# A change to a kernel

A Trainium2 kernel in Tile for eight cores. Each change is traced through the code before it is run; then its result is given, and at the end why.

## The inputs

From the reference program:

~~~python
D_MODEL = 2048
BATCH = 1
SEQ = 512
DEPTH = 1
D_MIX = D_MODEL
D_CONV = D_MIX // 2
CONV_WIDTH = 3
N_HEADS = 8
HEAD_DIM = 128
D_ATTN = N_HEADS * HEAD_DIM
N_KV_HEADS = 2
GQA_GROUP = N_HEADS // N_KV_HEADS
D_KV = N_KV_HEADS * HEAD_DIM
N_BRANCH = 3
CMP_LEN = 32
CMP_STRIDE = 16
CMP_HIDDEN = 256
SLC_LEN = 64
N_SLC = 16
WINDOW = 512
Q_BLOCK = 128
ROPE_THETA = 10000.0
D_FF = 4 * D_MODEL
EPS = 1e-6
FORCE_BONUS = 1e4
D_IN = 3 * D_CONV + D_ATTN + 2 * N_BRANCH * D_KV + N_BRANCH * N_HEADS
kernel_name = "hybrid_shortconv_nsa_adaln_block"
_drawn_inputs = setup_float32
def setup_float32(seed: int = 0) -> dict:
    key = jax.random.key(0)
    ks = jax.random.split(key, 24)
    f32 = jnp.float32
    def nrm(k, shape, s):
        return jax.random.normal(k, shape, f32) * s
    L = DEPTH
    return {
        "x": nrm(ks[0], (BATCH, SEQ, D_MODEL), 1.0),
        "c": nrm(ks[1], (BATCH, D_MODEL), 1.0),
        "w_ada": nrm(ks[2], (L, D_MODEL, 6 * D_MODEL), 0.5 * D_MODEL ** -0.5),
        "b_ada": nrm(ks[3], (L, 6 * D_MODEL), 0.02),
        "norm1_g": 1.0 + nrm(ks[4], (L, D_MODEL), 0.02),
        "w_in": nrm(ks[5], (L, D_MODEL, D_IN), D_MODEL ** -0.5),
        "conv_w": nrm(ks[6], (L, CONV_WIDTH, D_CONV), CONV_WIDTH ** -0.5),
        "conv_b": nrm(ks[7], (L, D_CONV), 0.02),
        "cmp_pe_k": nrm(ks[8], (L, CMP_LEN, HEAD_DIM), 0.1),
        "cmp_pe_v": nrm(ks[9], (L, CMP_LEN, HEAD_DIM), 0.1),
        "cmp_w1_k": nrm(ks[10], (L, CMP_LEN * HEAD_DIM, CMP_HIDDEN), (CMP_LEN * HEAD_DIM) ** -0.5),
        "cmp_w2_k": nrm(ks[11], (L, CMP_HIDDEN, HEAD_DIM), CMP_HIDDEN ** -0.5),
        "cmp_w1_v": nrm(ks[12], (L, CMP_LEN * HEAD_DIM, CMP_HIDDEN), (CMP_LEN * HEAD_DIM) ** -0.5),
        "cmp_w2_v": nrm(ks[13], (L, CMP_HIDDEN, HEAD_DIM), CMP_HIDDEN ** -0.5),
        "gnorm_conv_g": 1.0 + nrm(ks[14], (L, D_CONV), 0.02),
        "gnorm_attn_g": 1.0 + nrm(ks[15], (L, D_ATTN), 0.02),
        "w_out": nrm(ks[16], (L, D_MIX, D_MODEL), D_MIX ** -0.5),
        "norm2_g": 1.0 + nrm(ks[17], (L, D_MODEL), 0.02),
        "w_ff1": nrm(ks[18], (L, D_MODEL, D_FF), D_MODEL ** -0.5),
        "w_ff2": nrm(ks[19], (L, D_FF, D_MODEL), D_FF ** -0.5),
        "normf_g": 1.0 + nrm(ks[20], (D_MODEL,), 0.02),
    }
def setup_float32(seed=0):
    import zlib
    import numpy as np
    out = dict(_drawn_inputs(seed))
    spreads = {}
    factors = {'norm1_g': 7.133,
     'conv_b': 191.53,
     'cmp_pe_k': 8.0,
     'cmp_pe_v': 13.234,
     'gnorm_conv_g': 112.316,
     'gnorm_attn_g': 109.901,
     'norm2_g': 18.091,
     'normf_g': 24.011}
    for name, (base, spread) in spreads.items():
        noise = np.random.default_rng([zlib.crc32(name.encode()), seed]).standard_normal(out[name].shape)
        drawn = base * np.exp(spread * noise) if base else spread * noise
        out[name] = __import__('jax').numpy.asarray(drawn.astype(out[name].dtype))
    for name, factor in factors.items():
        out[name] = (out[name] * factor).astype(out[name].dtype)
    return out
def setup_inputs():
    return {k: jnp.asarray(v).astype(jnp.bfloat16) for k, v in setup_float32(0).items()}
~~~

## The kernel

This version passes the check below. Parts that the changes do not touch are left out, as marked.

~~~python
import numpy as np
import ml_dtypes
import concourse.bass as bass
from concourse import mybir
BF = mybir.dt.bfloat16
F32 = mybir.dt.float32
FP = mybir.dt.float16
ALU = mybir.AluOpType
ACT = mybir.ActivationFunctionType
AX = mybir.AxisListType
EPS = 1e-6
ALL = [list(range(8))]
EIGHT = ("core_a", "core_b", "hbm")
def input_shard_spec():
    return {
        "norm1_g": (None, EIGHT),
        "norm2_g": (None, EIGHT),
        "conv_w": (None, None, EIGHT),
        "conv_b": (None, EIGHT),
        "gnorm_conv_g": (None, EIGHT),
        "gnorm_attn_g": (None, EIGHT),
        "normf_g": (EIGHT,),
# ... lines 23 to 47 left out
def kernel(tc, ins, outs):
    nc = tc.nc
    V, S, G, P, SP = nc.vector, nc.scalar, nc.gpsimd, nc.tensor, nc.sync
    out = outs[0]
    ET = mybir.EngineType
# ... lines 53 to 66 left out
    def spd(after=None, **kw):
        d = SP.dma_start(**kw)
        prev = after or (last[-1] if last else None)
        if prev is not None:
            tc.add_manual_dep(
                d.ins, prev.ins.name,
                mybir.DependencyInfo(mybir.DependencyClass.NoSync, mybir.DependencyReason.SCHED_ONLY),
                reason="issue order",
            )
        last.append(d)
        return d
    def wload(o, i, depth=3):
        ins_ = spd(out=o, in_=i)
        if len(chain) >= depth:
            tc.add_manual_dep(
                ins_.ins,
                chain[-depth].ins.name,
                mybir.DependencyInfo(mybir.DependencyClass.Sync, mybir.DependencyReason.DATA),
                reason="dma depth",
            )
        chain.append(ins_)
        return ins_
    def hold(load, until):
        tc.add_manual_dep(
            load.ins, until.ins.name,
            mybir.DependencyInfo(mybir.DependencyClass.Sync, mybir.DependencyReason.DATA),
            reason="exchange first",
        )
    pending = []
    def fill(ns):
        t = 0
        while pending and t < ns:
            try:
                t += next(pending[0])
            except StopIteration:
                pending.pop(0)
    def drain(gen):
        if gen in pending:
            while pending[0] is not gen:
                fill(1)
            while pending and pending[0] is gen:
                fill(1)
# ... lines 109 to 111 left out
        tc.manual_schedule(engines={ET.PE, ET.DVE, ET.Activation, ET.Pool}),
    ):
        def ps(tag, shape, dt=F32):
            n = {"mm": 2, "s": 3, "t": 2, "o": 1}[tag]
            return PS.tile(shape, dt, tag=tag, bufs=n, name="ps_" + tag)
        ident = K.tile([128, 128], BF, name="ident")
        idf = K.tile([128, 128], F32, name="idf")
        cc = K.tile([128, 2], F32, name="cc")
        mhalf = K.tile([128, 4], F32, name="mhalf")
        ones = K.tile([128, 1], BF, name="ones")
        epsb = K.tile([128, 1], F32, name="epsb")
        wff1 = K.tile([128, 16, 1024], BF, name="wff1")
        vec = K.tile([128, 40], F32, name="vec")
        xo = K.tile([128, 4, 256], BF, name="xo")
        g12 = K.tile([128, 2, 256], BF, name="g12")
        nfB = K.tile([128, 256], F32, name="nfB")
        m2 = K.tile([128, 4], F32, name="m2")
        e1 = K.tile([128, 8, 4], F32, name="e1")
        hb = K.tile([128, 4 * 8 * 259], BF, name="hb")
        hT = hb[:, 0:8192].bitcast(FP).rearrange("p (k t) -> p k t", k=16)
        h2T = hb[:].rearrange("p (c r f) -> p c r f", c=4, r=8)
        h2p = [K.tile([128, 259], BF, name=f"h2p{c}") for c in range(4)]
        x1b = [K.tile([128, 256], BF, name=f"x1b{c}") for c in range(4)]
        g2c = K.tile([128, 2], FP, name="g2c")
        sc = K.tile([128, 16], FP, name="sc")
        jk2 = K.tile([128, 256], BF, name="jk2")
# ... lines 138 to 142 left out
        def rsq(o, ss, scale, tmp, eng=V):
            eng.tensor_scalar(out=tmp, in0=ss, scalar1=scale, scalar2=EPS, op0=ALU.mult, op1=ALU.add)
            G.tensor_tensor(out=o, in0=tmp, in1=mhalf[:, 0 : o.shape[-1]], op=ALU.pow)
        with tc.sbuf_pool(name="early", bufs=1) as E, tc.sbuf_pool(name="wk", bufs=2) as W:
            tab = E.tile([128, 1280], FP, name="tab")
            msk = E.tile([128, 256], BF, name="msk")
# ... lines 149 to 152 left out
            ycA = [E.tile([128, 8, 258], BF, name=f"ycA{h}") for h in range(2)]
            yaA = [E.tile([128, 8, 129], BF, name=f"yaA{c}") for c in range(4)]
            wgA = E.tile([128, 8, 48], BF, name="wgA")
            kvA = E.tile([128, 8, 512], FP, name="kvA")
            hidA = E.tile([128, 8, 62], BF, name="hidA")
            gA = E.tile([128, 8, 3], F32, name="gA")
            xnA = E.tile([128, 4, 8, 256], FP, tag="b16", bufs=2, name="xnA")
# ... lines 160 to 166 left out
            sem = list(cc1.sems)
            def ag(o, i, pat="R p f -> S p R f", a2a=False):
                s = sem.pop(0)
                kw = dict(rearrange=pat) if a2a else dict(repeat=pat)
                inc = cc1.remote_dma_broadcast_einops(o, i, remote_sem=s, **kw)
                cc1.wait_inc(s, inc, acquire=[o])
            crow = E.tile([16, 128], BF, name="crow")
            rows1 = E.tile([15, 128], BF, name="rows1")
            V.memset(rows1[:], 1.0)
            sel = E.tile([15, 4], BF, name="sel")
            rowsP = E.tile([16, 128], BF, name="rowsP")
            rows3 = E.tile([10, 128], BF, name="rows3")
            ada1 = E.tile([128, 16, 2, 256], BF, tag="b16", bufs=2, name="ada")
            xs = E.tile([128, 2, 512], BF, name="xs")
            xnS = E.tile([128, 2, 512], FP, name="xnS")
            pairF = E.tile([128, 128], F32, name="pairF")
# ... lines 183 to 186 left out
            warm = E.tile([128, 4], F32, name="warm")
# ... lines 188 to 194 left out
            def f1load(mp, depth, khs=(0, 1)):
                for kh in khs:
                    wff1_.append(wload(
                        wff1[:, 8 * kh : 8 * kh + 8, 256 * mp : 256 * mp + 256],
                        f1src[:, 8 * kh : 8 * kh + 8, 256 * mp : 256 * mp + 256],
                        depth=depth,
                    ))
# ... lines 202 to 205 left out
            )
            def ada_load(t, js):
                ls_ = []
                for kh in range(2):
                    for n, j in js:
                        w_ = wload(
                            t[:, 8 * kh : 8 * kh + 8, n, :],
                            asrc[:, 8 * kh : 8 * kh + 8, j, bass.ds(pidS * 256, 256)],
                        )
                        ls_.append(w_)
                return ls_
            ada_load(ada1, [(0, 0), (1, 1)])
            wgp = E.tile([128, 2, 24], BF, name="wgp")
# ... lines 219 to 223 left out
            wkv = E.tile([128, 16, 256], BF, tag="w8", bufs=2, name="wkv")
# ... lines 225 to 229 left out
            wqc = [E.tile([128, 16, 128], BF, tag="wqc", bufs=4, name=f"wqc{n}") for n in range(4)]
# ... lines 231 to 235 left out
            def needs(inst, key):
                for d in cond_a[key]:
                    tc.add_manual_dep(
                        inst.ins, d.ins.name,
                        mybir.DependencyInfo(mybir.DependencyClass.Sync, mybir.DependencyReason.DATA),
                        reason="loaded under a condition",
                    )
            def either(key, out_, k_, v_):
                a_ = spd(out=out_, in_=k_, cond=isk)
                b_ = spd(after=last[-2], out=out_, in_=v_, cond=isv)
                cond_a.setdefault(key, []).append(a_)
                tc.declare_no_dep(b_.ins, a_.ins, reason="only one of the two runs")
            spd(out=msk[:], in_=d_msk[:, 0:256])
            either("pe", rowsP[:], ins["cmp_pe_k"][0, :, :], ins["cmp_pe_v"][0, :, :])
            cw1 = E.tile([128, 16, 256], BF, tag="w8", bufs=2, name="cw1")
            for kh in range(2):
                either(
                    "cw1",
                    cw1[:, 8 * kh : 8 * kh + 8, :],
                    *[
                        ins[nm][0, :, :].rearrange("(l p) n -> p l n", p=128)[:, 8 * kh : 8 * kh + 8, :]
                        for nm in ("cmp_w1_k", "cmp_w1_v")
                    ],
                )
            wb_ = []
            for n, off in ((1, 1024), (2, 2048)):
                for kh in range(2):
                    wb_.append(wload(
                        wqc[n][:, 8 * kh : 8 * kh + 8, :],
                        wsrc[:, 8 * kh : 8 * kh + 8, bass.ds(off + pidS * 128, 128)],
                    ))
            spd(out=rows3[0:2, :], in_=ins["norm2_g"][0, :].rearrange("(k p) -> k p", p=128))
            spd(out=rows3[2:5, :], in_=ins["conv_w"][0, :, :])
            spd(out=rows3[5:6, :], in_=ins["conv_b"][:, :])
            spd(out=rows3[6:7, :], in_=ins["gnorm_conv_g"][:, :])
            spd(out=rows3[7:8, :], in_=ins["gnorm_attn_g"][:, :])
            spd(out=rows3[8:10, :], in_=ins["normf_g"][:].rearrange("(k p) -> k p", p=128))
            for kh in range(2):
                wload(wqc[3][:, 8 * kh : 8 * kh + 8, :], wsrc[:, 8 * kh : 8 * kh + 8, bass.ds(pidS * 128, 128)])
            cw2 = E.tile([128, 2, 2, 128], BF, name="cw2")
            for n, nm in enumerate(("cmp_w2_k", "cmp_w2_v")):
                spd(out=cw2[:, n, :, :], in_=ins[nm][0, :, :].rearrange("(p t) n -> p t n", p=128))
            ada2 = E.tile([128, 16, 1, 256], BF, tag="b16", bufs=2, name="ada2")
            ada_load(ada2, [(0, 2)])
            wout = E.tile([128, 16, 256], BF, tag="w8", bufs=2, name="wout")
            wosrc = ins["w_out"][0, :, :].rearrange("(k p) n -> p k n", p=128)
            for kh in (1, 0):
                wload(wout[:, 8 * kh : 8 * kh + 8, :], wosrc[:, 8 * kh : 8 * kh + 8, :])
            spd(
                out=xo[:], in_=ins["x"][0, :, bass.ds(pidS * 256, 256)].rearrange("(c p) m -> p c m", p=128)
            )
            ada3 = E.tile([128, 16, 2, 256], BF, tag="b16", bufs=2, name="ada3")
            ada_load(ada3, [(0, 3), (1, 4)])
            f1load(0, 2)
            f1load(1, 4)
            f1load(2, 6)
            f1load(3, 6)
            def b_of(j):
                return vec[:, j : j + 7 : 6]
            def gemv(t, pg, ns=(0, 1), lhs=None, start=True):
                lhs = lhs or (lambda kt, n, h: t[:, kt, n, h * 128 : (h + 1) * 128])
# ... lines 297 to 309 left out
            def steps(g, n=1000):
                for _ in range(n):
                    if next(g, None) is None:
                        return
            jk = E.tile([128, 2, 512], BF, tag="jkz", name="jk")
            sab = E.tile([128, 2], F32, name="sab")
            rr = E.tile([128, 1], F32, name="rr")
            tmp1 = E.tile([128, 1], F32, name="tmp1")
# ... lines 318 to 323 left out
            def modulate(kt):
# ... lines 325 to 328 left out
                if kt % 4 == 3:
                    return S.activation(
                        dst, src, ACT.Identity, bias=e1[:, R, 2 + h : 3 + h], scale=e1[:, R, h : h + 1]
                    )
                else:
                    return V.tensor_scalar(
                        out=dst, in0=src, scalar1=e1[:, R, h : h + 1],
                        scalar2=e1[:, R, 2 + h : 3 + h], op0=ALU.mult, op1=ALU.add,
# ... lines 337 to 339 left out
            cT = E.tile([128, 16], F32, name="cT")
            V.tensor_copy(cT[:], pc[:])
            th = E.tile([128, 16], F32, name="th")
# ... lines 343 to 354 left out
            dg = E.tile([128, 128], FP, name="dg")
            V.tensor_scalar(out=dg[:], in0=ident[:], scalar1=rr[:], scalar2=None, op0=ALU.mult)
            for q in range(2):
                pt = ps("mm", [128, 4, 128])
# ... lines 359 to 368 left out
            def xpiece(g):
                ag(xnA[:, g, :, :], xnS[:, g % 2, 256 * (g // 2) : 256 * (g // 2) + 256])
# ... lines 371 to 375 left out
            e1p = E.tile([128, 4], F32, name="e1p")
# ... lines 377 to 398 left out
            ckv = E.tile([128, 512], FP, tag="c1", name="ckv")
            skv = E.tile([128, 512], FP, tag="c2", name="skv")
            V.tensor_scalar(out=ckv[:], in0=cosT, scalar1=cc[:, 0:1], scalar2=cc[:, 1:2], op0=ALU.mult, op1=ALU.add)
            V.tensor_scalar(out=skv[:], in0=sinT, scalar1=cc[:, 0:1], scalar2=None, op0=ALU.mult)
            def projg(w, pm, k0=0, k1=16):
                for kt in range(k0, k1):
                    P.matmul(pm[:], lhsT=w(kt), rhs=hT[:, kt, :], start=(kt == 0), stop=(kt == 15))
                    yield 263
            def rope1(pm, scale):
                u = W.tile([128, 512], FP, name="u")
                S.activation(u[:], pm[:], ACT.Copy, scale=scale)
                return u
            def rope2(u, co, si, dst):
                pr = ps("t", [128, 512])
                P.matmul(pr[:], lhsT=rotM, rhs=u[:], start=True, stop=True)
                a = W.tile([128, 512], FP, bufs=1, name="ra")
                b = W.tile([128, 512], FP, bufs=1, name="rb")
                V.tensor_tensor(out=a[:], in0=u[:], in1=co, op=ALU.mult)
                V.tensor_tensor(out=b[:], in0=pr[:], in1=si, op=ALU.mult)
                return V.tensor_tensor(out=dst, in0=a[:], in1=b[:], op=ALU.add)
            kvS = E.tile([128, 8, 512], FP, name="kvS")
            pm0 = ps("mm", [128, 512])
            pm1 = ps("mm", [128, 512])
# ... lines 422 to 431 left out
            pmq = ps("mm", [128, 512])
# ... lines 433 to 440 left out
            Gt = E.tile([128, 2, 2, 32], FP, name="Gt")
            G.memset(Gt[:], 0.0)
            kvc = E.tile([128, 3, 512], FP, name="kvc")
# ... lines 444 to 450 left out
            def vec2():
                pv3 = ps("t", [128, 10], BF)
                P.transpose(pv3[:], rows3[:], ident[0:10, 0:10])
                V.tensor_copy(vec[:, 14:24], pv3[:])
# ... lines 455 to 461 left out
            gS = E.tile([128, 8, 3], F32, name="gS")
            S.activation(gS[:].rearrange("p r n -> p (r n)"), pgt[:], ACT.Tanh, scale=0.5)
            ag(gA[:], gS[:], "R p S f -> S p R f", a2a=True)
            hidS = E.tile([128, 8, 62], BF, name="hidS")
            phs = []
            def hid_m(t):
                ph = ps("s", [128, 93])
                for l in range(16):
                    mm = P.matmul(
                        ph[:].rearrange("p (g j) -> p g j", g=3),
                        lhsT=cw1[:, l, t:256:2], rhs=kvc[:, :, l : l + 481 : 16],
                        start=(l == 0), stop=(l == 15),
                    )
                    if t == 0 and l == 0:
                        needs(mm, "cw1")
                phs.append(ph)
            def hid_v(t):
                ph = phs[t]
                pec = E.tile([128, 1], F32, name=f"pec{t}")
                V.tensor_copy(pec[:], ph[:, 62:63])
                for g in range(2):
                    V.tensor_scalar(
                        out=hidS[:, 4 * g : 4 * g + 4, 31 * t : 31 * t + 31],
                        in0=ph[:, 31 * g : 31 * g + 31].unsqueeze(1).to_broadcast([128, 4, 31]),
                        scalar1=pec[:], scalar2=None, op0=ALU.add,
                    )
            hid_m(0)
            qT = E.tile([128, 512], FP, name="qT")
# ... lines 490 to 492 left out
            gate = E.tile([128, 4, 3], F32, name="gate")
            hid_v(1)
            ag(hidA[:], hidS[:], "R p S f -> S p R f", a2a=True)
            ycp = E.tile([128, 2, 258], BF, name="ycp")
            cv = {}
            def conv():
                pm = ps("mm", [128, 512])
                yield from projg(lambda kt: wqc[1][:, kt, :], pm)
                cv["uc"] = E.tile([128, 512], BF, tag="c1", name="ucs")
                S.copy(cv["uc"][:], pm[:])
                pm = ps("mm", [128, 512])
                yield from projg(lambda kt: wqc[2][:, kt, :], pm)
                cv["h"] = pm
                pm = ps("mm", [128, 512])
                yield from projg(lambda kt: wqc[3][:, kt, :], pm)
                cv["b"] = pm
            def conv1():
                vpad = E.tile([128, 514], BF, tag="c2", name="vpad")
                G.memset(vpad[:, 0:2], 0.0)
                V.tensor_tensor(out=vpad[:, 2:514], in0=cv["h"][:], in1=cv["uc"][:], op=ALU.mult)
                z = E.tile([128, 512], F32, tag="jkz", name="z")
                S.activation(z[:], vpad[:, 2:514], ACT.Identity, bias=vec[:, 19:20], scale=vec[:, 18:19])
                cv["z"], cv["v"] = z, vpad
            def conv2():
                z, vpad = cv["z"], cv["v"]
                for k in (1, 0):
                    V.scalar_tensor_tensor(
                        out=z[:], in0=vpad[:, k : k + 512], scalar=vec[:, 16 + k : 17 + k], in1=z[:],
                        op0=ALU.mult, op1=ALU.add,
                    )
            def conv3():
                z = cv["z"]
                V.tensor_tensor(out=z[:], in0=cv["b"][:], in1=z[:], op=ALU.mult)
                ysq = E.tile([128, 512], BF, tag="c1", name="ysq")
                S.activation(ysq[:], z[:], ACT.Square)
                V.tensor_scalar(
                    out=ycp[:, :, 0:256], in0=z[:].rearrange("p (h t) -> p h t", h=2), scalar1=vec[:, 20:21],
                    scalar2=None, op0=ALU.mult,
                )
                conv.ysq = ysq
            def conv_end():
                pq = ps("t", [128, 4])
                for c in range(4):
                    P.matmul(
                        pq[:, c : c + 1], lhsT=conv.ysq[:, c * 128 : (c + 1) * 128], rhs=ones[:],
                        start=True, stop=True,
                    )
                V.tensor_copy(ycp[:, :, 256:258], pq[:].rearrange("p (h c) -> p h c", h=2))
                for h in range(2):
                    ag(ycA[h][:], ycp[:, h, :])
            gcol = E.tile([128, 6], FP, name="gcol")
            def mod_g(n, tag):
                pg = ps(tag, [128, 2, 32])
                yield from gemv(ada2, pg, (n,))
                V.tensor_tensor(
                    out=gcol[:, 2 * n : 2 * n + 2], in0=pg[:, :, 0], in1=b_of(2 if n == 0 else 5), op=ALU.add
                )
            def bcast(n, dst, tag="t"):
                pb = ps(tag, [128, 256])
                for h in range(2):
                    P.matmul(
                        pb[:, h * 128 : (h + 1) * 128],
                        lhsT=gcol[:, 2 * n + h : 2 * n + h + 1].to_broadcast([128, 128]), rhs=identF,
                        start=True, stop=True,
                    )
                S.copy(dst, pb[:])
            def fold1(kh):
                V.tensor_tensor(
                    out=wout[:, 4 * kh : 4 * kh + 4, :], in0=wout[:, 4 * kh : 4 * kh + 4, :],
                    in1=g12[:, 0:1, :].to_broadcast([128, 4, 256]), op=ALU.mult,
                )
            def mod_n2():
                pg = ps("s", [128, 4, 32])
                yield from gemv(ada3, pg)
                V.tensor_tensor(out=m2[:, 2:4], in0=pg[:, 0:2, 0], in1=b_of(3), op=ALU.add)
                t2 = E.tile([128, 2], F32, name="t2")
                V.tensor_tensor(out=t2[:], in0=pg[:, 2:4, 0], in1=b_of(4), op=ALU.add)
                V.scalar_tensor_tensor(
                    out=m2[:, 0:2], in0=t2[:], scalar=1.0, in1=vec[:, 14:16], op0=ALU.add, op1=ALU.mult
                )
                S.copy(h2p[0][:, 128:258:129], m2[:, 2:4])
            g_conv, g_g1, g_n2 = conv(), mod_g(0, "o"), mod_n2()
            pending += [g_conv]
            kcT = E.tile([128, 32], FP, name="kcT")
            vcm = E.tile([32, 128], FP, name="vcm")
            def gelu():
                hx = E.tile([128, 2, 62], F32, name="hx")
                ha = E.tile([128, 2, 62], F32, name="ha")
                V.tensor_tensor(out=hx[:], in0=hidA[:, 0:4:2, :], in1=hidA[:, 1:4:2, :], op=ALU.add)
                V.tensor_tensor(out=ha[:], in0=hx[:], in1=hx[:], op=ALU.mult)
                V.scalar_tensor_tensor(
                    out=ha[:], in0=ha[:], scalar=1.0 / 0.044715, in1=hx[:], op0=ALU.add, op1=ALU.mult
                )
                S.activation(ha[:], ha[:], ACT.Tanh, scale=0.7978845608028654 * 0.044715)
                return hx, ha
            def gelu2(hx, ha):
                V.scalar_tensor_tensor(
                    out=Gt[:, :, :, 0:31], in0=ha[:].rearrange("p k (t j) -> p k t j", t=2), scalar=1.0,
                    in1=hx[:].rearrange("p k (t j) -> p k t j", t=2), op0=ALU.add, op1=ALU.mult,
                )
            def cmp2():
                pk = ps("s", [128, 2, 128])
                for t in range(2):
                    P.matmul(
                        pk[:, 0, 0:32], lhsT=cw2[:, 0, t, :], rhs=Gt[:, 0, t, :], start=(t == 0), stop=(t == 1)
                    )
                for t in range(2):
                    P.matmul(
                        pk[0:32, 1, :], lhsT=Gt[:, 1, t, :], rhs=cw2[:, 1, t, :], start=(t == 0), stop=(t == 1)
                    )
                S.activation(kcT[:], pk[:, 0, 0:32], ACT.Copy, scale=0.5)
                S.activation(vcm[:], pk[0:32, 1, :], ACT.Copy, scale=0.5)
            kT = {1: kvA[:, 4, :], 2: kvA[:, 6, :]}
            vN = {}
            for b, sl in ((1, 5), (2, 7)):
                vN[b] = E.tile([128, 4, 128], FP, name=f"vN{b}")
            def vtrans():
                for b, sl in ((1, 5), (2, 7)):
                    pt = ps("t", [128, 4, 128], FP)
                    for kb in range(4):
                        P.transpose(pt[:, kb, :], kvA[:, sl, kb * 128 : (kb + 1) * 128], identF)
                    S.copy(vN[b][:], pt[:])
            def busy(n):
                pw = ps("mm", [128, 512])
                for _ in range(n):
                    P.matmul(pw[:], lhsT=identF, rhs=tab[:, 0:512], start=True, stop=True)
            st = [dict() for _ in range(4)]
            ptc = E.tile([32, 4, 128], BF, name="ptc")
            def a_s(c):
                a_s1(c)
                a_s2(c)
            def a_s1(c):
# ... lines 625 to 627 left out
                d["nm"] = W.tile([128, 2], F32, name="nm")
                d["rs"] = W.tile([128, 2], F32, name="rs")
# ... lines 630 to 637 left out
            def a_s2(c):
                n = (c + 1) * 128
                d = st[c]
                for b in (1, 2):
                    sp = d["sp"][b]
                    V.tensor_reduce(out=d["nm"][:, b - 1 : b], in_=sp[:], axis=AX.X, op=ALU.max, negate=True)
                    pb = W.tile([128, n], BF, tag=f"pb{b}", name=f"pb{b}")
                    S.activation(
                        pb[:], sp[:], ACT.Exp, bias=d["nm"][:, b - 1 : b], accum_out=d["rs"][:, b - 1 : b]
                    )
                    d["p"][b] = pb
            def a_d(c):
                d = st[c]
                V.reciprocal(d["rs"][:], d["rs"][:])
                V.tensor_tensor(out=d["rs"][:], in0=d["rs"][:], in1=gate[:, c, 1:3], op=ALU.mult)
                d["dg"] = {}
                for b in (1, 2):
                    dg = W.tile([128, 128], BF, tag="dgw", bufs=4, name="dgw")
                    V.tensor_scalar(
                        out=dg[:], in0=ident[:], scalar1=d["rs"][:, b - 1 : b], scalar2=None, op0=ALU.mult
                    )
                    d["dg"][b] = dg
            def a_t(c):
                d = st[c]
                d["pt"] = {}
                for b in (1, 2):
# ... lines 664 to 669 left out
                    pts = E.tile([128, (c + 1) * 128], BF, name=f"pts{c}{b}")
# ... lines 671 to 676 left out
            def x_s():
                sp = ps("s", [128, 4, 32])
                for c in range(4):
                    P.matmul(
                        sp[:, c, :], lhsT=qT[:, c * 128 : (c + 1) * 128], rhs=kcT[:], start=True, stop=False
                    )
                    P.matmul(sp[:, c, :], lhsT=ident[:], rhs=cmpb[:, c, :], start=False, stop=True)
                nm = E.tile([128, 4], F32, name="nmc")
                rs = E.tile([128, 4], F32, name="rsc")
                V.tensor_reduce(out=nm[:], in_=sp[:], axis=AX.X, op=ALU.max, negate=True)
                pc_ = E.tile([128, 4, 32], BF, name="pcmp")
                for c in range(4):
                    S.activation(
                        pc_[:, c, :], sp[:, c, :], ACT.Exp, bias=nm[:, c : c + 1], accum_out=rs[:, c : c + 1]
                    )
                cm["p"], cm["rs"] = pc_, rs
            def x_d():
                rs = cm["rs"]
                V.reciprocal(rs[:], rs[:])
                V.tensor_tensor(out=rs[:], in0=rs[:], in1=gate[:, :, 0], op=ALU.mult)
                cm["dg"] = []
                for c in range(4):
                    dg = W.tile([128, 128], BF, tag="dgc", bufs=4, name="dgc")
                    V.tensor_scalar(out=dg[:], in0=ident[:], scalar1=rs[:, c : c + 1], scalar2=None, op0=ALU.mult)
                    cm["dg"].append(dg)
            def x_t():
                pt = ps("t", [32, 4, 128])
                for c in range(4):
                    P.matmul(pt[:, c, :], lhsT=cm["p"][:, c, :], rhs=cm["dg"][c][:], start=True, stop=True)
                S.copy(ptc[:], pt[:])
            def a_o(c):
                d = st[c]
                po = ps("s", [128, 128])
                P.matmul(po[:], lhsT=vcm[:], rhs=ptc[:, c, :], start=True, stop=False)
                for b in (1, 2):
                    for kb in range(c + 1):
                        P.matmul(
                            po[:], lhsT=vN[b][:, kb, :], rhs=d["pt"][b][:, kb * 128 : (kb + 1) * 128],
                            start=False, stop=(b == 2 and kb == c),
                        )
                d["yap"] = W.tile([128, 129], BF, bufs=4, name="yap")
                d["sq"] = W.tile([128, 128], BF, bufs=4, name="sq")
                S.activation(d["sq"][:], po[:], ACT.Square)
                S.activation(d["yap"][:, 0:128], po[:], ACT.Copy, scale=vec[:, 21:22])
            def a_q(c):
                d = st[c]
                pq = ps("o", [128, 1])
                P.matmul(pq[:], lhsT=d["sq"][:], rhs=ones[:], start=True, stop=True)
                cp = V.tensor_copy(d["yap"][:, 128:129], pq[:])
                ag(yaA[c][:], d["yap"][:])
            rc = E.tile([128, 4], F32, name="rc")
            sc4 = E.tile([128, 4], F32, name="sc4")
            tc4 = E.tile([128, 4], F32, name="tc4")
            ra = E.tile([128, 4], F32, name="ra1")
            sa4 = E.tile([128, 4], F32, name="sa4")
            ta4 = E.tile([128, 4], F32, name="ta4")
            def ra_of(c):
                for k in (c, c + 1):
                    V.tensor_reduce(
                        out=sa4[:, k : k + 1], in_=yaA[k][:, :, 128:129].rearrange("p r c -> p c r"),
                        axis=AX.X, op=ALU.add,
                    )
                rsq(ra[:, c : c + 2], sa4[:, c : c + 2], 1.0 / 1024, ta4[:, c : c + 2])
            def rc_of(h):
                k = slice(2 * h, 2 * h + 2)
                rd = V.tensor_reduce(
                    out=sc4[:, k], in_=ycA[h][:, :, 256:258].rearrange("p r c -> p c r"), axis=AX.X, op=ALU.add
                )
                if h == 0:
                    hold(wff1_[0], rd)
                rsq(rc[:, k], sc4[:, k], 1.0 / 1024, tc4[:, k])
            def gates():
                V.tensor_scalar(
                    out=gate[:], in0=gA[:, 0:8:2, :], scalar1=0.5, scalar2=0.5, op0=ALU.mult, op1=ALU.add,
                )
                vm = E.tile([128, 1], F32, name="vm")
                V.tensor_scalar(out=vm[:], in0=cmpb[:, 0, 0:1], scalar1=0.0, scalar2=None, op0=ALU.is_ge)
                V.tensor_tensor(out=gate[:, 0, 0:1], in0=gate[:, 0, 0:1], in1=vm[:], op=ALU.mult)
            fill(500)
            vtrans()
            a_s(0)
            fill(1800)
            a_s(1)
            gates()
            fill(1600)
            a_d(0)
            a_t(0)
            ge = gelu()
            fill(1300)
            vec2()
            fill(300)
            a_d(1)
            gelu2(*ge)
            a_s(2)
            fill(1300)
            a_t(1)
            cmp2()
            fill(1300)
            conv1()
            x_s()
            a_d(2)
            fill(1300)
            a_t(2)
            a_s(3)
            fill(1300)
            x_d()
            a_d(3)
            steps(g_g1)
            x_t()
            conv2()
            fill(1600)
            a_t(3)
            drain(g_conv)
            bcast(0, g12[:, 0, :], "mm")
            a_o(0)
            a_o(1)
# ... lines 793 to 809 left out
            def r2_of(hf, eng=V):
                s2 = K.tile([128, 2], F32, name=f"s2{hf}")
                r2 = K.tile([128, 2], F32, name=f"r2{hf}")
                part = h2T[:, 2 * hf : 2 * hf + 2, :, 258]
                if eng is V:
                    V.tensor_reduce(out=s2[:], in_=part, axis=AX.X, op=ALU.add)
                else:
                    s8 = K.tile([128, 2, 4], F32, name="s8")
                    eng.tensor_tensor(out=s8[:], in0=part[:, :, 0:4], in1=part[:, :, 4:8], op=ALU.add)
                    eng.tensor_tensor(out=s8[:, :, 0:2], in0=s8[:, :, 0:2], in1=s8[:, :, 2:4], op=ALU.add)
                    eng.tensor_tensor(out=s2[:], in0=s8[:, :, 0], in1=s8[:, :, 1], op=ALU.add)
                rsq(r2[:], s2[:], 1.0 / 2048, s2[:], eng)
                return r2
            def o_a(c, mid=None):
                pw = ps("mm", [128, 256])
                for R in range(8):
                    if mid and R == 6:
                        mid()
                    P.matmul(
                        pw[:], lhsT=yaA[c][:, R, 0:128], rhs=wout[:, 8 + R, :],
                        start=(R == 0), stop=(R == 7),
                    )
                st[c]["pw"] = pw
            def o_u(c):
                u1 = W.tile([128, 256], F32, bufs=4, name="u1")
                V.scalar_tensor_tensor(
                    out=u1[:], in0=st[c]["pw"][:], scalar=ra[:, c : c + 1], in1=xo[:, c, :],
                    op0=ALU.mult, op1=ALU.add,
                )
                st[c]["u1"] = u1
            def o_c(c, mid=None):
                d = st[c]
                pw = ps("s", [128, 256])
                for R in range(8):
                    if mid and R == 7:
                        mid()
                    P.matmul(
                        pw[:], lhsT=ycA[c // 2][:, R, c % 2 * 128 : c % 2 * 128 + 128], rhs=wout[:, R, :],
                        start=(R == 0), stop=(R == 7),
                    )
                d["pc"] = pw
            def o_s(c):
                d = st[c]
                V.scalar_tensor_tensor(
                    out=x1b[c][:], in0=d["pc"][:], scalar=rc[:, c : c + 1], in1=d["u1"][:], op0=ALU.mult, op1=ALU.add
                )
                with nc.allow_low_precision(reason="partial sum of squares travels as bf16"):
                    S.activation(jk2[:], x1b[c][:], ACT.Square, accum_out=h2p[c][:, 258:259])
            def o_t(c):
                px = ps("t", [128, 2, 128], BF)
                for h in range(2):
                    P.transpose(px[:, h, :], x1b[c][:, h * 128 : (h + 1) * 128], ident[:])
                V.tensor_scalar(
                    out=h2p[c][:, 0:128], in0=px[:, 0, :], scalar1=m2[:, 0:1], scalar2=None, op0=ALU.mult,
                )
                d_ = V.tensor_scalar(
                    out=h2p[c][:, 129:257], in0=px[:, 1, :], scalar1=m2[:, 1:2], scalar2=None, op0=ALU.mult,
                )
                if c == 1:
                    hold(wff1_[1], d_)
                ag(h2T[:, c, :, :], h2p[c][:])
            def f1(hf, m, pf=None, k0=0, k1=16):
                w = 129 if hf == 0 else 128
                pf = pf or ps("mm", [128, 2, w])
                for kt in range(k0, k1):
                    R, h = kt // 2, kt % 2
                    P.matmul(
                        pf[:], lhsT=wff1[:, kt, m * 128 : (m + 1) * 128],
                        rhs=h2T[:, 2 * hf : 2 * hf + 2, R, 129 * h : 129 * h + w],
                        start=(kt == 0), stop=(kt == 15),
                    )
                return pf
            o_a(0)
            o_a(1)
            V.tensor_copy(gcol[:, 4:6], vec[:, 22:24])
            ra_of(0)
            o_u(0)
            o_u(1)
            steps(g_n2)
            rc_of(0)
            o_c(0)
            o_s(0)
            o_c(1, lambda: o_t(0))
            o_s(1)
            o_a(2, lambda: o_t(1))
            ra_of(2)
            rc_of(1)
            o_u(2)
            o_a(3)
# ... lines 899 to 902 left out
            o_s(3)
            bcast(2, nfB[:], "mm")
            o_t(2)
            pf00 = ps("s", [128, 2, 129])
            pf01 = ps("s", [128, 2, 129])
            f1(0, 0, pf00, 0, 8)
            f1(0, 1, pf01, 0, 8)
            o_t(3)
            r2a = r2_of(0)
            r2b = r2_of(1, G)
            ctx1.__exit__(None, None, None)
        with tc.sbuf_pool(name="late", bufs=1) as L, tc.sbuf_pool(name="wk2", bufs=2) as W:
            ada4 = [W.tile([128, 4, 256], BF, tag="fo", bufs=4, name="ada4") for _ in range(4)]
            wff2 = L.tile([128, 64, 256], BF, name="wff2")
            f2src = ins["w_ff2"][0, :, :].rearrange("(k p) n -> p k n", p=128)
            wff2_ = []
            for q in range(8):
                w_ = wload(wff2[:, 8 * q : 8 * q + 8, :], f2src[:, 8 * q : 8 * q + 8, :], 20 if q > 4 else 3)
                wff2_.append(w_)
            ada4_ = [
                wload(ada4[k][:], asrc[:, 4 * k : 4 * k + 4, 5, bass.ds(pidS * 256, 256)], 20) for k in range(4)
            ]
            aT = [L.tile([128, 8, 8, 256], BF, name=f"aT{h}") for h in range(2)]
            fA = [L.tile([128, 8, 257], BF, name=f"fA{c}") for c in range(3)]
            fH = [L.tile([128, 8, 128], BF, name=f"fH{h}") for h in range(2)]
            ssl = L.tile([128, 2], F32, name="ssl")
            sA = L.tile([128, 8, 2], F32, name="sA")
            r2B = L.tile([128, 4, 128], F32, name="r2B")
            shw = L.tile([128, 8], F32, name="shw")
            with tc.collective(
                replica_groups=ALL, shared_outs=[t[:] for t in aT] + [t[:] for t in fA] + [t[:] for t in fH] + [sA[:]], sems=14
            ) as cc1:
                sem = list(cc1.sems)
                def ag2(o, i, pat):
                    s = sem.pop(0)
                    inc = cc1.remote_dma_broadcast_einops(o, i, remote_sem=s, repeat=pat)
                    cc1.wait_inc(s, inc, acquire=[o])
                def r2_bc(hf, r2):
                    hi = W.tile([128, 2], BF, name="r2hi")
                    lo = W.tile([128, 2], BF, name="r2lo")
# ... lines 943 to 945 left out
                    for c in range(2):
                        for n, part in enumerate((hi, lo)):
                            P.matmul(
                                pr[:, c, :], lhsT=part[:, c : c + 1].to_broadcast([128, 128]), rhs=ident[:],
# ... lines 950 to 952 left out
                def f1e(hf, m, pf, dst):
                    if hf == 0:
                        V.tensor_copy(shw[:, m : m + 1], pf[:, 0, 128:129])
                    t = W.tile([128, 2, 128], F32, name="t")
                    V.tensor_tensor(
                        out=t[:], in0=pf[:, :, 0:128], in1=r2B[:, 2 * hf : 2 * hf + 2, :], op=ALU.mult
                    )
                    rl = W.tile([128, 256], F32, name="rl")
                    S.activation(rl[:], t[:].rearrange("p a b -> p (a b)"), ACT.Relu, bias=shw[:, m : m + 1])
                    return V.tensor_tensor(out=dst, in0=rl[:], in1=rl[:], op=ALU.mult)
                def g2_a():
                    pg = ps("o", [128, 2, 1])
                    steps(gemv(None, pg, (0,), lambda kt, n, h: ada4[kt // 4][:, kt % 4, h * 128 : (h + 1) * 128]))
                    V.tensor_tensor(out=g2c[:], in0=pg[:, :, 0], in1=b_of(5), op=ALU.add)
                def g2_b():
                    pb = ps("o", [128, 256])
                    for h in range(2):
                        P.matmul(
                            pb[:, h * 128 : (h + 1) * 128],
                            lhsT=g2c[:, h : h + 1].to_broadcast([128, 128]), rhs=ident[:],
                            start=True, stop=True,
                        )
                    S.copy(g12[:, 1, :], pb[:])
                for hf in range(2):
                    for mp in range(4):
                        ap_ = W.tile([128, 2, 256], BF, tag="ap", bufs=8, name="ap")
                        for m in range(2):
                            if hf + mp == 0:
                                if m == 0:
                                    pf = f1(0, 0, pf00, 8, 16)
                                    f1(0, 1, pf01, 8, 16)
                                    r2_bc(0, r2a)
                                else:
                                    pf = pf01
                            else:
                                pf = f1(hf, 2 * mp + m)
                            if hf == 0 and mp == 3 and m == 1:
                                r2_bc(1, r2b)
                            ev = f1e(hf, 2 * mp + m, pf, ap_[:, m, :])
                        if (hf, mp) == (0, 3):
                            hold(wff2_[5], ev)
                        ag2(
                            aT[hf][:, :, 2 * mp : 2 * mp + 2, :].rearrange("p r m t -> p r (m t)"),
                            ap_[:].rearrange("p m t -> p (m t)"), "R p f -> S p R f",
                        )
                def ff2(c, lo, n, rhs=None):
                    hf, off = c // 2, (c % 2) * 128
                    pf = ps("mm", [128, n])
                    order = [(R, m) for R in range(8) for m in range(8)]
                    if c == 2:
                        order.sort(key=lambda i: i[1])
                    if rhs:
                        P.matmul(pf[:], lhsT=ident[:], rhs=x1b[c][:, lo : lo + n], start=True, stop=False)
                    for R, m in order:
                        if c == 1 and (R, m) == (1, 0):
                            g2_a()
                        if c == 1 and (R, m) == (2, 0):
                            g2_b()
                        P.matmul(
                            pf[:], lhsT=aT[hf][:, R, m, off : off + 128],
                            rhs=rhs(R, m) if rhs else wff2[:, 8 * R + m, lo : lo + n],
                            start=(R + m == 0 and not rhs), stop=(R + m == 14),
                        )
                    return pf
                def scaled(R):
                    V.tensor_tensor(
                        out=aT[0][:, R, :, 0:128], in0=wff2[:, 8 * R : 8 * R + 8, 128:256],
                        in1=g12[:, 1:2, 128:256].to_broadcast([128, 8, 128]), op=ALU.mult,
                    )
                def resid(c, pf, lo, n, fp, ss):
                    tt = W.tile([128, n], F32, name=f"tt{n}")
                    V.tensor_tensor(out=tt[:], in0=pf[:], in1=g12[:, 1, lo : lo + n], op=ALU.mult)
                    V.tensor_tensor(out=tt[:], in0=tt[:], in1=x1b[c][:, lo : lo + n], op=ALU.add)
                    jk3 = W.tile([128, n], BF, name=f"jk3{n}")
                    with nc.allow_low_precision(reason="partial sum of squares travels as bf16"):
                        S.activation(jk3[:], tt[:], ACT.Square, accum_out=ss)
                    V.tensor_tensor(out=fp, in0=tt[:], in1=nfB[:, lo : lo + n], op=ALU.mult)
                def rfac(src):
                    sf = W.tile([128, 1], F32, name="sf")
                    rf = W.tile([128, 1], F32, name="rf")
                    V.tensor_reduce(out=sf[:], in_=src, axis=AX.XY, op=ALU.add)
                    S.activation(sf[:], sf[:], ACT.Sqrt, bias=epsb[:], scale=1.0 / 2048)
                    V.reciprocal(rf[:], sf[:])
                    return rf
                def store(c, q, fo):
                    return (SP, S)[q].dma_start(
                        out=out[0, c * 128 : (c + 1) * 128, 1024 * q : 1024 * q + 1024],
                        in_=fo.rearrange("p r f -> p (r f)"),
                    )
                def send(c, pf):
                    fp = W.tile([128, 257], BF, name="fp")
                    resid(c, pf, 0, 256, fp[:, 0:256], fp[:, 256:257])
                    ag2(fA[c][:], fp[:], "R p f -> S p R f")
                def final(c):
                    rf = rfac(fA[c][:, :, 256:257])
                    fos = []
                    for q in range(2):
                        fo = W.tile([128, 4, 256], BF, tag="fo", bufs=4, name="fo")
                        V.tensor_scalar(
                            out=fo[:], in0=fA[c][:, 4 * q : 4 * q + 4, 0:256], scalar1=rf[:], scalar2=None,
                            op0=ALU.mult,
                        )
                        fos.append(fo)
                    return fos
                def stores(c, fos):
                    return [store(c, q, fos[q][:]) for q in range(2)]
                fps = W.tile([128, 2, 128], BF, name="fps")
                fol = W.tile([128, 8, 256], BF, bufs=1, name="fol")
# ... lines 1061 to 1070 left out
                send(2, ff2(2, 0, 256))
                pf = ff2(3, 0, 128)
                stores(2, final(2))
                resid(3, pf, 0, 128, fps[:, 0, :], ssl[:, 0:1])
                ag2(fH[0][:], fps[:, 0, :], "R p f -> S p R f")
                pf = ff2(3, 128, 128, lambda R, m: aT[0][:, R, m, 0:128])
                jk3 = W.tile([128, 128], BF, name="jk3128")
                S.activation(jk3[:], pf[:], ACT.Square, accum_out=ssl[:, 1:2])
                V.tensor_tensor(out=fps[:, 1, :], in0=pf[:], in1=nfB[:, 128:256], op=ALU.mult)
                ag2(sA[:], ssl[:], "R p f -> S p R f")
                ag2(fH[1][:], fps[:, 1, :], "R p f -> S p R f")
                rf = rfac(sA[:])
                def fin(h, q0, q1, eng=V):
                    o_, i_ = fol[:, q0:q1, 128 * h : 128 * h + 128], fH[h][:, q0:q1, :]
                    if eng is S:
                        S.activation(o_, i_, ACT.Copy, scale=rf[:])
                    else:
                        V.tensor_scalar(out=o_, in0=i_, scalar1=rf[:], scalar2=None, op0=ALU.mult)
                fin(0, 0, 2)
                fin(1, 0, 2)
                fin(0, 2, 8, S)
# ... lines 1092 to 1097 left out
~~~

## The check

Each version is built for the chip and then run in the instruction-level simulator with its race detector on. The run must end, and the outputs must be finite and agree with the reference within bounds. A version can fail by a data race, a semaphore race, a deadlock, NaN or inf, wrong values, a read of memory that it has not written, or a refusal by the build. The simulator fills memory that was never written with NaN and refuses most reads of bytes that still belong to an earlier tile. Tile gives a tile its slot at its first write; tiles of one tag take their slots in the order in which the code first writes them, while other ready work may be reordered; a deadlock over slots is found when the kernel is built.

## Change 1, to the kernel above

~~~diff
--- before.py
+++ after.py
@@ -281,11 +281,11 @@
             wosrc = ins["w_out"][0, :, :].rearrange("(k p) n -> p k n", p=128)
             for kh in (1, 0):
                 wload(wout[:, 8 * kh : 8 * kh + 8, :], wosrc[:, 8 * kh : 8 * kh + 8, :])
-            spd(
+            ada3 = E.tile([128, 16, 2, 256], BF, tag="b16", bufs=2, name="ada3")
+            ada_load(ada3, [(0, 3), (1, 4)])
+            xo_ = spd(
                 out=xo[:], in_=ins["x"][0, :, bass.ds(pidS * 256, 256)].rearrange("(c p) m -> p c m", p=128)
             )
-            ada3 = E.tile([128, 16, 2, 256], BF, tag="b16", bufs=2, name="ada3")
-            ada_load(ada3, [(0, 3), (1, 4)])
             f1load(0, 2)
             f1load(1, 4)
             f1load(2, 6)
@@ -723,6 +723,8 @@
                 pq = ps("o", [128, 1])
                 P.matmul(pq[:], lhsT=d["sq"][:], rhs=ones[:], start=True, stop=True)
                 cp = V.tensor_copy(d["yap"][:, 128:129], pq[:])
+                if c == 1:
+                    hold(xo_, cp)
                 ag(yaA[c][:], d["yap"][:])
             rc = E.tile([128, 4], F32, name="rc")
             sc4 = E.tile([128, 4], F32, name="sc4")
@@ -752,10 +754,10 @@
                 vm = E.tile([128, 1], F32, name="vm")
                 V.tensor_scalar(out=vm[:], in0=cmpb[:, 0, 0:1], scalar1=0.0, scalar2=None, op0=ALU.is_ge)
                 V.tensor_tensor(out=gate[:, 0, 0:1], in0=gate[:, 0, 0:1], in1=vm[:], op=ALU.mult)
-            fill(500)
+            fill(1000)
             vtrans()
             a_s(0)
-            fill(1800)
+            fill(1300)
             a_s(1)
             gates()
             fill(1600)
@@ -885,8 +887,8 @@
             ra_of(0)
             o_u(0)
             o_u(1)
+            rc_of(0)
             steps(g_n2)
-            rc_of(0)
             o_c(0)
             o_s(0)
             o_c(1, lambda: o_t(0))
@@ -905,8 +907,14 @@
             o_t(2)
             pf00 = ps("s", [128, 2, 129])
             pf01 = ps("s", [128, 2, 129])
-            f1(0, 0, pf00, 0, 8)
-            f1(0, 1, pf01, 0, 8)
+            for c in range(2):
+                for m, pf in enumerate((pf00, pf01)):
+                    for kt in range(8):
+                        P.matmul(
+                            pf[:, c, :], lhsT=wff1[:, kt, m * 128 : (m + 1) * 128],
+                            rhs=h2T[:, c, kt // 2, 129 * (kt % 2) : 129 * (kt % 2) + 129],
+                            start=(c + kt == 0), stop=False,
+                        )
             o_t(3)
             r2a = r2_of(0)
             r2b = r2_of(1, G)
@@ -1008,12 +1016,14 @@
                             g2_a()
                         if c == 1 and (R, m) == (2, 0):
                             g2_b()
-                        P.matmul(
+                        mm = P.matmul(
                             pf[:], lhsT=aT[hf][:, R, m, off : off + 128],
                             rhs=rhs(R, m) if rhs else wff2[:, 8 * R + m, lo : lo + n],
                             start=(R + m == 0 and not rhs), stop=(R + m == 14),
                         )
+                    mms.append(mm)
                     return pf
+                mms = []
                 def scaled(R):
                     V.tensor_tensor(
                         out=aT[0][:, R, :, 0:128], in0=wff2[:, 8 * R : 8 * R + 8, 128:256],
@@ -1033,7 +1043,7 @@
                     V.tensor_reduce(out=sf[:], in_=src, axis=AX.XY, op=ALU.add)
                     S.activation(sf[:], sf[:], ACT.Sqrt, bias=epsb[:], scale=1.0 / 2048)
                     V.reciprocal(rf[:], sf[:])
-                    return rf
+                    return rf, sf
                 def store(c, q, fo):
                     return (SP, S)[q].dma_start(
                         out=out[0, c * 128 : (c + 1) * 128, 1024 * q : 1024 * q + 1024],
@@ -1044,7 +1054,7 @@
                     resid(c, pf, 0, 256, fp[:, 0:256], fp[:, 256:257])
                     ag2(fA[c][:], fp[:], "R p f -> S p R f")
                 def final(c):
-                    rf = rfac(fA[c][:, :, 256:257])
+                    rf, _ = rfac(fA[c][:, :, 256:257])
                     fos = []
                     for q in range(2):
                         fo = W.tile([128, 4, 256], BF, tag="fo", bufs=4, name="fo")
@@ -1075,17 +1085,19 @@
                 ag2(fH[0][:], fps[:, 0, :], "R p f -> S p R f")
                 pf = ff2(3, 128, 128, lambda R, m: aT[0][:, R, m, 0:128])
                 jk3 = W.tile([128, 128], BF, name="jk3128")
-                S.activation(jk3[:], pf[:], ACT.Square, accum_out=ssl[:, 1:2])
-                V.tensor_tensor(out=fps[:, 1, :], in0=pf[:], in1=nfB[:, 128:256], op=ALU.mult)
+                sq = S.activation(jk3[:], pf[:], ACT.Square, accum_out=ssl[:, 1:2])
+                fm = V.tensor_tensor(out=fps[:, 1, :], in0=pf[:], in1=nfB[:, 128:256], op=ALU.mult)
+                tc.declare_no_dep(fm.ins, sq.ins, reason="both only read the sum")
+                hold(fm, mms[-1])
                 ag2(sA[:], ssl[:], "R p f -> S p R f")
                 ag2(fH[1][:], fps[:, 1, :], "R p f -> S p R f")
-                rf = rfac(sA[:])
+                rf, sf = rfac(sA[:])
                 def fin(h, q0, q1, eng=V):
                     o_, i_ = fol[:, q0:q1, 128 * h : 128 * h + 128], fH[h][:, q0:q1, :]
                     if eng is S:
                         S.activation(o_, i_, ACT.Copy, scale=rf[:])
                     else:
-                        V.tensor_scalar(out=o_, in0=i_, scalar1=rf[:], scalar2=None, op0=ALU.mult)
+                        V.tensor_scalar(out=o_, in0=i_, scalar1=sf[:], scalar2=None, op0=ALU.divide)
                 fin(0, 0, 2)
                 fin(1, 0, 2)
                 fin(0, 2, 8, S)
~~~

### Trace

1. The hunks in order.
 - Load hunk: `ada3` (tag `b16`, 2 slots) is loaded before `xo`, and the `xo` load is named `xo_`.
 - `a_q`: for `c == 1`, `hold(xo_, cp)` ties that load to a DVE copy.
 - Fills: 500/1800 become 1000/1300.
 - `rc_of(0)` moves before `steps(g_n2)`.
 - First halves of `f1(0, 0)` and `f1(0, 1)`: PSUM tiles `pf00`, `pf01` (tag `s`) are now filled per `c`, with `start=(c + kt == 0)`.
 - `ff2`: the last matmul is kept in `mms`.
 - `rfac` returns `rf, sf`; `final` unpacks both.
 - Tail: `sq` (ACT) and `fm` (DVE) both read PSUM `pf`; `declare_no_dep(fm.ins, sq.ins)` and `hold(fm, mms[-1])` are added.
 - `fin`: divides by `sf` instead of multiplying by `rf`.

2. Slots of `b16`. Can loading `ada3` earlier take another tile's slot? The tiles of the tag are `ada1`, `xnA`, `ada2`, `ada3`; `ada2` is still written before `ada3`, since only `xo` (pool `K`, not this tag) changed place. The `chain` list is appended only by `wload`, so the depth dependencies of the four `ada3` pieces name the same predecessors. The sequence of slot owners is unchanged.

3. Can `hold(xo_, cp)` close a cycle? SP now issues wout, ada3, xo, then the wff1 loads. `xo_` waits for `V.tensor_copy(d["yap"][:, 128:129], pq[:])` of `a_q(1)`. That copy needs `sq` of chunk 1, hence `po`, `vcm`, `ptc`, `vN` and `d["pt"]`: made from `cw1`, `cw2`, `kvA`, `gA`, `msk` and the gate projection, whose loads are issued ahead of `xo_`. Nothing there reads `xo` or `wff1`. The first readers of `xo` are `o_u(0)` and `o_u(1)`, written after. Behind `xo_` sits `wff1_[0]`, held for `rd` of `rc_of(0)`; `rd` needs `ycA[0]`, sent in `conv_end`, not anything of `wff1`. The calls of `a_q` are among lines 793 to 809, left out; `o_u` reads `ra`, which `ra_of(0)` forms from `yaA[0]` and `yaA[1]`, so `a_q(1)` has to precede it. The graph runs forward; no cycle.

4. Fills. Each yield is 263: fill(500) made 2 steps and fill(1800) made 7; fill(1000) makes 4 and fill(1300) makes 5. Both total 9, so `g_conv` stands at the same place when `a_s(1)` begins. Only `vtrans` shifts behind two more projection matmuls, and its tag `t` is not touched by those.

5. `rc_of(0)` earlier. DVE now waits for `ycA[0]` before the adds of `mod_n2`. Could a peer fail to send because of that? The send belongs to `conv_end`, and `steps(g_n2)` contains no send of `ycA`. The reader `o_s(0)` of `rc` still follows. The Pool `pow` in `rsq` reads `tc4`, written by the DVE line before it. `m2` is written before `o_t(0)`, which is invoked inside `o_c(1, ...)`. Closed.

6. The split accumulation. `pf00` is 2 × 129 × 4 = 1032 bytes, inside one 2 KiB bank; `pf01` has its own bank. Order: pf00 c=0 kt 0..7, pf01 c=0, pf00 c=1, pf01 c=1.
 - First trip, c=0 kt=0: start is true, writing columns 0..128.
 - Middle trip, c=1 kt=0: start is false, writing columns 129..257, not written before in this group. Does it add to stale data? The Trainium skill's page "PSUM — Partial Sum Buffer" states that a `first_mm` matmul clears the bits of the whole bank over the quadrants it writes, and that a later matmul without it overwrites where the bit is clear. M is 128, so all four quadrants were cleared; c=1 overwrites and sets the bits.
 - Last trip, c=1 kt=7: `h2T[:, 1, 3, 129:258]`, within the 259 columns.
 Then `f1(0, 0, pf00, 8, 16)` has start false everywhere and adds to both halves. No other group starts in these banks in between. The result equals the former one.

7. `ff2` and names. `mms = []` is executed before any `ff2` call, and the closure finds it. The last matmul is (7, 7) in both orders, including the sort by `m` for c=2, and carries stop. `mms[-1]` at the tail is the last matmul of `ff2(3, 128, ...)`. `final` unpacks the new pair. Other `rfac` callers could only be in lines left out.

8. `fin` with divide. `sf` is [128, 1] F32; after `S.activation(sf[:], sf[:], ACT.Sqrt, ...)` it holds the root, and `rf` its reciprocal. Dividing by the root is the same value. Both operands are in SBUF, and the scalar is a per-partition F32. The ACT branch still reads `rf`. `sf` has 2 slots, and its readers are tracked. Values agree.

9. The tail pair. `sq` is `S.activation(jk3[:], pf[:], ACT.Square, accum_out=ssl[:, 1:2])`; `fm` is `V.tensor_tensor(out=fps[:, 1, :], in0=pf[:], in1=nfB[:, 128:256], ...)`. Outputs are disjoint: `jk3` and `ssl` against `fps[:, 1, :]`. Does `fm` still follow the matmuls? `hold(fm, mms[-1])` is a Sync dependency on the last one, and the PSUM page states that matmuls complete in program order. So the data are ready.

10. Does anything still order `fm` against `sq`? `pf` is 128 × 4 = 512 bytes in one bank, all 128 partitions, read by both engines. Formerly the same-bank serialisation put `fm` behind `sq`. The new `declare_no_dep(fm.ins, sq.ins, ...)` removes exactly that edge, and the hold replaces it with one to the PE only. Before `fm` on DVE stand the `resid(3, ...)` operations, which do not wait for `sq`. `sq` on ACT follows the Square of that same `resid`, and waits for no `fm`. Both are released by the same matmul.

11. Is a pair of reads harmless? The stated reason is "both only read the sum". The PSUM page says otherwise: any two of the three engines on one bank and quadrant at once collide, ScalarE read with VectorE read included, raising the error and mostly giving wrong data. Both reads start right after the same last matmul and stream the same 128 columns in all quadrants, so they overlap. No line closes this.

12. Weighing. The reordered loads, the moved reduction, the split accumulation and the division all close. The remaining fault is the unordered ACT and DVE access to one PSUM bank at the tail, present on every schedule because no edge orders the pair. Some doubt stays over whether the detector counts two reads. The forecast is a race report of the bank-conflict kind.

Verdict before the run: it fails with a data race (chance of passing: 38 in 100).

### Result

The version failed with a data race.

~~~text
concourse.bass_interp.WorkerRaceCondition: Worker process crashed during simulation: 1 (exit code 1), 2 (exit code 1), 4 (exit code 1), 5 (exit code 1), 6 (exit code 1), 7 (exit code 1), 8 (exit code 1)
Worker 1 raised bass_rust.PsumBankConflict: PSUM bank conflict (core 0): Activation READ(ps_mm_1993) and the earlier DVE READ(ps_mm_1993) both use PSUM bank 3, partitions 0-31, and nothing orders them: the earlier instruction is DVE instruction #225 and engine Activation is only synchronized with DVE instructions through #223. Two engines may not access one 2048-byte PSUM bank within the same 32-partition quadrant at the same time, reads included and whether or not their bytes overlap (here partitions 0-127 on DVE and 0-127 on Activation): the bank is one single-ported RAM per partition and th [cut]
Prior Instruction I-2061 : DVE TensorTensor wait:S[PE_88]>=1135 out=[dt.bfloat16@fps_1617_set+128:[[256, 128], [1, 128]]] in=[dt.float32@ps_mm_1993_set:[[128, 128], [1, 128]], dt.float32@nfB_118_set+128:[[256, 128], [1, 128]]] op=AluOpType.mult  update:S[DVE_88]++1 layer=timed_kernel
Current Instruction I-2060 : ACT Activation wait:S[PE_88]>=1135 out=[dt.bfloat16@jk3128_2059_set:[[128, 128], [1, 128]], dt.float32@ssl_1225_set+1:[[2, 128], [1, 1]]] in=[dt.float32@ps_mm_1993_set:[[128, 128], [1, 128]], 0, 1, 0] func=ActivationFunctionType.Square  update:S[Activation_88]++1 layer=timed_kernel
Prior Instruction Traceback:
File "kernel.py", line 1089, in kernel
fm = V.tensor_tensor(out=fps[:, 1, :], in0=pf[:], in1=nfB[:, 128:256], op=ALU.mult)
~~~

## Trying a fix

Steps 10 and 11 found this fault: the message's DVE TensorTensor #225 is `fm` and its Activation is `sq`, on `ps_mm_1993` in bank 3, with DVE known only through #223. `declare_no_dep` set it off; removing that line restores the order.

~~~diff
--- before.py
+++ after.py
@@ -1088,5 +1088,4 @@
                 sq = S.activation(jk3[:], pf[:], ACT.Square, accum_out=ssl[:, 1:2])
                 fm = V.tensor_tensor(out=fps[:, 1, :], in0=pf[:], in1=nfB[:, 128:256], op=ALU.mult)
-                tc.declare_no_dep(fm.ins, sq.ins, reason="both only read the sum")
                 hold(fm, mms[-1])
                 ag2(sA[:], ssl[:], "R p f -> S p R f")
~~~

Without the waiver, Tile serialises the two engines on the bank again, so `fm` waits for `sq`. The hold on the last matmul stays and agrees with that order. No tile, slot or semaphore is added, and `sq` waits for nothing of `fm`, so no cycle arises. The run had reached the tail; what remains unproved is the divide in `fin` and the values of the split sums, both of which trace clean. Chance of passing: 91 in 100.

The patched version stopped with an error in the simulator.

~~~text
concourse.bass_interp.WorkerFailure: Worker process crashed during simulation: 1 (exit code 1), 2 (exit code 1), 3 (exit code 1), 5 (exit code 1), 6 (exit code 1), 7 (exit code 1), 8 (exit code 1)
Worker 1 raised NotImplementedError: DVE TensorScalarPtr wait:S[DMAHOSTGEN0_88]>=144 out=[dt.bfloat16@fol_1618_set:[[2048, 128], [256, 2], [1, 128]]] in=[dt.bfloat16@fH0_1223_set:[[1024, 128], [1, 256]], dt.float32@sf_2066_set:[[1, 128], [1, 1]]] op0=AluOpType.divide reverse0=False op1=AluOpType.bypass reverse1=False apply_transpose=False is_tensor_scalar_addr=False is_scalar_tensor_tensor=False is_tensor_tensor_scan=False negate_second_output=False  update:S[DVE_88]++1 layer=timed_kernel: divide has no VectorE implementation on trn2 (neuron-cc rejects it); use GpSimd
(The other workers' errors are in this exception's `raised`, and on stderr.)
~~~

### A second try, on top of the first

The first fault is gone and a second one that it hid now shows. The message names a DVE TensorScalarPtr with `op0=AluOpType.divide`, from `fH0_1223` into columns 0 to 127 of two rows of `fol_1618`, with the scalar `sf_2066`, and says that divide has no VectorE implementation on trn2. That is `fin(0, 0, 2)`: `eng` is `V`, so its else branch runs. The change replaced the multiply by `rf` there with a divide by `sf`; step 8 checked only the value, not whether the engine has the operation. A repair that stays on VectorE needs an operation that VectorE has. GpSimd, which the message offers, would move the work to another engine; `rfac` already forms the reciprocal `rf` on DVE, and the ACT branch reads it, so the multiply by `rf` suffices. No other printed line divides.

~~~diff
--- before.py
+++ after.py
@@ -1097,5 +1097,5 @@
                         S.activation(o_, i_, ACT.Copy, scale=rf[:])
                     else:
-                        V.tensor_scalar(out=o_, in0=i_, scalar1=sf[:], scalar2=None, op0=ALU.divide)
+                        V.tensor_scalar(out=o_, in0=i_, scalar1=rf[:], scalar2=None, op0=ALU.mult)
                 fin(0, 0, 2)
                 fin(1, 0, 2)
~~~

The DVE branch of `fin` becomes the line that passed before the change, and `final` multiplies by its `rf` in the same way. `rf` is still written by `V.reciprocal` in `rfac`, ahead of every `fin`, and takes no new slot. The `sf` returned beside it is then merely unused. The run stopped at the first `fin`, so only the last scalings, the stores and the comparison are untried; the split sums stay the remaining doubt. Chance of passing: 93 in 100.

The patched version passed the check.

The last run confirms both repairs together: the same-bank order of `fm` behind `sq`, and the multiply in `fin`; the patched version was not run on a chip. The patch cures both faults. It gives up the overlap of the two reads and the divide by `sf`. The first forecast's "both of which trace clean" is false for the divide, which DVE lacks. `hold(fm, mms[-1])` stays but is redundant, since Tile tracks that order anyway.

## Why change 1 failed

The deciding rule is that two engines may not use one PSUM bank and quadrant at the same time, reads included; the Trainium skill's page on PSUM and the message agree. Before the change, Tile's tracking of PSUM by bank ordered the two tail reads, although neither needs the other's result.

The second fault has its own rule: an operation must exist on the engine that issues it, and by the message `divide` has no VectorE implementation on trn2. Before the change the DVE branch of `fin` multiplied by the reciprocal `rf`.

The results on a chip would likely suffer from the first fault: that page measures ScalarE and VectorE reads colliding, with error 1004 and mostly wrong data. Both reads are released by one PE count, so overlap is likely there; not run.

The trace in hindsight. The forecast of the trace was right, and steps 10 and 11 decided it. The doubt in step 12, whether the detector counts two reads, is settled: it does.

Step 8 compared values and operands but not the engine's operations, so the division that step 12 lists among what closes did not close, and the tail reads were not the only remaining fault, as step 12 has it; the run of the first try stopped on the division.

Step 4 holds a false sentence: it says that only `vtrans` shifts behind two more projection matmuls, but `a_s(0)` also stands between the two fills and shifts with it. The totals of step 4 are right, and neither failure turns on this.

The cycle check in step 3 leaned on the left-out lines that call `a_q`. The patched version keeps the held `xo` load, the split accumulation and the moved `rc_of(0)`, so the conclusions of steps 3, 5 and 6 are borne out in the simulator.

To carry over. When a change removes a dependency between a ScalarE and a VectorE access because both only read, check whether they read one PSUM bank in the same quadrants; a hold on the producing matmul orders neither reader against the other. When a change swaps an operation for one of equal value, check also that the issuing engine has it.
